# A change to a kernel

A Trainium2 kernel in raw Bass. Each change is traced through the code before it is run; then its result is given, and at the end why.

## The inputs

From the reference program:

~~~python
D_MODEL = 1024
BATCH = 1
SEQ = 128
DEPTH = 2
DEC_BATCH = 1
DEC_SEQ = 128
PAST_LEN = 128
GRID_W = 64
N_EVEN = (DEPTH + 1) // 2
N_ODD = DEPTH // 2
HEAD_DIM = 64
NAT_HEADS = 8
NAT_WIN_H = 8
NAT_WIN_W = 16
DIFF_HEADS = 4
NAT_WIDTH = NAT_HEADS * HEAD_DIM
DIFF_WIDTH = DIFF_HEADS * 2 * HEAD_DIM
EVEN_IN = 3 * NAT_WIDTH + 3 * DIFF_WIDTH
EVEN_OUT = NAT_WIDTH + DIFF_WIDTH
ROPE_THETA = 10000.0
Q_BLOCK = 128
DN_HEADS = 8
DN_DK = 128
DN_DV = 128
DN_QK_WIDTH = DN_HEADS * DN_DK
DN_WIDTH = DN_HEADS * DN_DV
DN_CONV_CH = 2 * DN_QK_WIDTH + DN_WIDTH
DN_CONV = 3
DN_CHUNK = 64
ODD_IN = DN_CONV_CH + 4 * DN_HEADS + DN_WIDTH
N_EXPERTS = 16
N_GROUPS = 4
EXPERTS_PER_GROUP = N_EXPERTS // N_GROUPS
TOP_K = 2
EXPERT_FF = 512
ALPHA = (2 * DEPTH) ** 0.25
BETA = (8 * DEPTH) ** -0.25
EPS = 1e-5
kernel_name = 'nat_diffattn_deltanet_moe_diffusion_step'
F32 = jnp.float32
~~~

The reference program's inputs, by name, type and shape:

~~~text
x_prompt: float32 [1, 128, 1024]
x_sample: float32 [1, 128, 1024]
cache_nat_k: float32 [1, 1, 128, 8, 64]
cache_nat_v: float32 [1, 1, 128, 8, 64]
cache_diff_k: float32 [1, 1, 128, 4, 2, 64]
cache_diff_v: float32 [1, 1, 128, 4, 128]
state_delta: float32 [1, 1, 2, 8, 128, 128]
c: float32 [1, 1024]
c_ctx: float32 [1024]
w_in_even: float32 [1, 1024, 3072]
w_out_even: float32 [1, 1024, 1024]
nat_bias: float32 [1, 8, 15, 31]
diff_lam: float32 [1, 4, 64]
diff_subln: float32 [1, 128]
w_in_odd: float32 [1, 1024, 4128]
conv_odd: float32 [1, 3, 3072]
a_log_odd: float32 [1, 2, 8]
dt_bias_odd: float32 [1, 2, 8]
onorm_odd: float32 [1, 128]
w_out_odd: float32 [1, 1024, 1024]
ada_w: float32 [2, 1024, 6144]
ada_b: float32 [2, 6144]
ln_g: float32 [2, 2, 1024]
ln_b: float32 [2, 2, 1024]
router_w: float32 [1024, 16]
router_b: float32 [16]
moe_wg: float32 [2, 16, 1024, 512]
moe_wu: float32 [2, 16, 1024, 512]
moe_wd: float32 [2, 16, 512, 1024]
~~~

## The kernel

This version passes the check below. Parts that the changes do not touch are left out, as marked.

~~~python
from contextlib import ExitStack
import math
import concourse.bass as bass
from concourse import mybir
P = 128
D = 1024
KC = D // P
T = 256
SLOT = 4096
RING = 6
DEPTH = 2
N_EXP = 16
# ... lines 13 to 20 stand in the diff
LEVELS = 7
# ... lines 22 to 28 left out
for _n, _w in (("ident", 128), ("mean", 128), ("le", 128), ("gt", 128), ("ge", 128), ("lt", 128),
# ... lines 30 to 32 left out
N_CONST = _at
# ... lines 34 to 36 left out
for _n, _w in (("cond", KC * 2), ("ada_b", 192), ("ln_g", 4 * 16), ("ln_b", 4 * 16), ("router", KC * 16),
               ("router_b", 16), ("subln", 1), ("onorm", 1), ("conv", 24 * 3), ("a_log", 16),
               ("dt_bias", 16), ("w_ab", KC * 32)):
# ... lines 40 to 42 left out
def build_program(nc, slots, x_t, consts, even_consts, params, nat_kc, nat_vc, diff_kc, diff_vc, nat_bias, lam_in, state0,
                  y_out, nk_out, nv_out, dk_out, dv_out, st_out):
    ctx = ExitStack()
    with ctx:
        def sb(name, shape):
            return ctx.enter_context(nc.sbuf_tensor(name, shape, F32))
        ring = sb("ring", [P, RING, SLOT])
        res = sb("res", [P, KC, T])
        act_t = sb("act_t", [P, KC, T])
        cst = sb("cst", [P, N_CONST])
        par = sb("par", [P, N_PARAM])
        mod = sb("mod", [P, 192])
# ... lines 55 to 61 stand in the diff
            return cst[:, a:b]
# ... lines 63 to 68 left out
        ident = c_("ident")
        sems = {}
        def S(name):
            if name not in sems:
                sems[name] = ctx.enter_context(nc.semaphore(name))
            return sems[name]
        slot_full = [S(f"slot_full{k}") for k in range(RING)]
        slot_free = [S(f"slot_free{k}") for k in range(RING)]
        mod_v = mod[:, :].rearrange("p (l j c s) -> p l j c s", l=DEPTH, j=6, c=KC)
# ... lines 78 to 85 left out
        cond_t = take(16)
# ... lines 87 to 107 left out
        o_ss = take(16)
# ... lines 109 to 114 stand in the diff
                a_at[0] = 0
            a_at[0] += n
            assert a_at[0] <= 17408, a_at[0]
# ... lines 118 to 162 left out
        for w, f in zip(sets, free_q):
# ... lines 164 to 166 left out
        s0 = act_t[:, :, :].rearrange("p c n -> p (c n)").rearrange("p (d h n) -> p d h n", d=2, h=HEADS)
        def bcast(ap, n):
            return ap.unsqueeze(2).to_broadcast([ap.shape[0], ap.shape[1], n])
# ... lines 170 to 188 stand in the diff
            eng.drain().then_inc(S("phase_done"), 1)
            eng.wait_ge(S("phase_done"), 4 * meet_n[name])
        def at_ring(n0, off=0):
            return (n0 + off) % RING, (n0 + off) // RING
        def wait_slot(eng, n0, off=0, turns=None):
            k, t = at_ring(n0, off)
            if turns is None:
                eng.wait_ge(slot_full[k], 16 * (t + 1))
# ... lines 197 to 221 stand in the diff
            sl = slice(site * 16, site * 16 + 16)
            shift, scale = (mod_v[:, l, j + i].rearrange("p c s -> p (c s)") for i in range(2))
            ch.link(dve.tensor_scalar(scale, scale, 1.0, None, ALU.add))
            ch.link(dve.tensor_tensor(mod_g[:, sl], p_("ln_g")[:, sl], scale, ALU.mult))
            ch.link(dve.tensor_tensor(mod_b[:, sl], p_("ln_b")[:, sl], scale, ALU.mult))
            ch.link(dve.tensor_tensor(mod_b[:, sl], mod_b[:, sl], shift, ALU.add))
        def ln_pe(pe, site):
            for half, (name, src) in enumerate((("ln_mean", res), ("ln_var", act_t))):
                if half == 1:
                    pe.wait_ge(S("ln_sq"), site + 1)
                for c in range(KC):
                    last = pe.matmul(bank[6 + half][:, 0:T], c_("mean"), src[:, c, :], start=(c == 0), stop=(c == KC - 1))
                last.then_inc(S(name), 1)
        def ln_act(act, ch, site):
            act.wait_ge(S("ln_centred"), site + 1)
            act.activation(act_t[:, :, :], res[:, :, :], ACT.Square).then_inc(S("ln_sq"), 1)
# ... lines 238 to 240 left out
            act.activation(t, t, ACT.Exp, scale=-0.5).then_inc(S("ln_rstd"), 1)
        def ln_dve(dve, ch, site):
            dve.wait_ge(S("ln_mean"), site + 1)
            mean = bank[6][:, 0:T].unsqueeze(1).to_broadcast([P, KC, T])
            dve.tensor_tensor(res[:, :, :], res[:, :, :], mean, ALU.subtract).then_inc(S("ln_centred"), 1)
# ... lines 246 to 274 left out
        def second_round(eng, i, n, layer, body, skipped=None):
# ... lines 276 to 281 left out
        def first_slot(eng, i, n, most=2 * T):
# ... lines 283 to 287 left out
        def moe_pe(pe, layer, n0):
# ... lines 289 to 322 left out
            def gate_up_products(n, par, window, wait):
                for m in range(2):
                    k = (n0 + 3 * n + m) % RING
                    if wait:
                        wait_slot(pe, n0, 3 * n + m, wait[0])
# ... lines 328 to 341 left out
            def gate_up(i, n):
                at = first_slot(pe, i, n)
                gate_up_products(n, n % 2, bass.ds(at, P), (i,)).then_inc(S("gu_done"), 1)
                second_round(pe, i, n, L, lambda base: round2(i, n, base))
                pe.wait_ge(S("round2"), nth(i, n) * N_R2 + (N_R2 + 16 * N_R2 * L))
            def round2(i, n, base):
                at = first_slot(pe, i, n, 2 * T - CAP)
                if not (i is None and n == 0):
                    pe.wait_ge(S("he_ready"), nth(i, n) + 16 * L)
                gate_up_products(n, 1 - n % 2, bass.ds(at + CAP, P), None).then_inc(S("round2"), 1)
                wait_slot(pe, n0, 3 * n + 2, i)
# ... lines 353 to 357 left out
            def down(i, n):
                wait_slot(pe, n0, 3 * n + 2, i)
# ... lines 360 to 387 left out
        def moe_act(act, ch, layer, n0):
            L = layer
            act.wait_ge(S("logits"), L + 1)
            act.activation(scores, bank[0][:, 0:32], ACT.Exp, scale=-1.0).then_inc(S("sig_exp"), 1)
            for n in range(4):
                s, q = n // 2, n % 2
                act.wait_ge(S("htok_done"), 4 * L + n + 1)
                act.activation(h_tok[:, s, q * 512:(q + 1) * 512], bank[2 + n][:, :], ACT.Copy).then_inc(S("htok_copied"), 1)
            for c in range(KC):
                act.wait_ge(S("xg_done"), c + 1 + 8 * L)
                act.activation(xg[:, c, 0:512], bank[2 + c % 4][:, :], ACT.Copy).then_inc(S("xg_copied"), 1)
# ... lines 399 to 403 left out
            act.sem_inc(S("y_copied"), 4)
            def silu(i, n):
                act.wait_ge(S("gu_done"), nth(i, n) + (1 + 16 * L))
                act.activation(sg[:, n % 2, :], bank[n % 2][:, :], ACT.Silu).then_inc(S("silu_done"), 1)
                def body(base):
                    act.wait_ge(S("round2"), base + 1)
                    act.activation(sg2, bank[1 - n % 2][:, :], ACT.Silu).then_inc(S("round2"), 1)
                    at = first_slot(act, i, n, 2 * T - CAP)
# ... lines 412 to 417 left out
                for m in range(2):
                    act.sem_inc(slot_free[at_ring(n0, 3 * n + m)[0]], 1)
            def y_copy(i, n):
                at = first_slot(act, i, n)
# ... lines 422 to 427 left out
                act.sem_inc(slot_free[at_ring(n0, 3 * n + 2)[0]], 1)
# ... lines 429 to 441 left out
        def moe_dve(dve, ch, layer, n0):
# ... lines 443 to 524 left out
            def he_product(i, n):
# ... lines 526 to 530 left out
                second_round(dve, i, n, L, body, lambda: dve.sem_inc(S("round2"), N_R2))
# ... lines 532 to 548 left out
        def out_pe(pe, layer, n0):
            for q in range(2):
                k = wait_slot(pe, n0, q)
# ... lines 552 to 559 left out
        def out_dve(dve, ch, layer, n0):
            for q in range(2):
                for b in range(2):
                    dve.wait_ge(S("mix_done"), 4 * layer + 2 * q + b + 1)
                    for o in range(2):
                        for s in range(2):
                            c = 4 * q + 2 * b + o
                            r = res[:, c, s * P:(s + 1) * P]
                            last = dve.scalar_tensor_tensor(r, bank[2 * q + b][:, o * T + s * P:o * T + (s + 1) * P],
                                                            gate_col(layer, 2, c, s), r, ALU.mult, ALU.add)
                dve.sem_inc(slot_free[at_ring(n0, q)[0]], 1)
            ch.link(last)
        BATCHES = [(s, d, hq) for s in range(2) for hq in range(2) for d in range(2)]
        def lev(b2, lv, u):
            return b2 * 2 * (LEVELS - 1) + 2 * (lv - 1) + u + 1
        def delta_pe(pe):
            def tr(i):
# ... lines 577 to 579 left out
                for s in range(2):
# ... lines 581 to 587 stand in the diff
                for c in range(KC):
                    last = pe.matmul(bank[i % 3][:, 0:T], w[:, c, (i % 4) * P:(i % 4 + 1) * P], act_t[:, c, :],
                                     start=(c == 0), stop=(c == KC - 1))
# ... lines 591 to 612 stand in the diff
                last = pe.matmul(bank[7][:, i * 16:i * 16 + 16], c_(m), gv[:, :, d, :], start=True, stop=True)
# ... lines 614 to 616 left out
            for n in range(8):
# ... lines 618 to 620 left out
                for j in range(4):
                    h = 4 * hq + j
                    last = pe.transpose(bank[n % 4][:, j * P:(j + 1) * P],
                                        dqkv[:, s, w * 1024 + h * P:w * 1024 + (h + 1) * P], ident)
# ... lines 625 to 627 left out
            for b2 in range(4):
# ... lines 629 to 643 left out
                for u in range(2):
                    b = 2 * b2 + u
                    w = sets[u]
                    pe.wait_ge(S("xt0_ready"), b + 1)
                    for j in range(4):
# ... lines 649 to 659 stand in the diff
                        if lv == 1:
                            pe.wait_ge(S("x0_copied"), 2 * b2 + u + 1)
                        else:
                            pe.wait_ge(S("x_summed"), lev(b2, lv - 1, u))
# ... lines 664 to 667 left out
                    for u in range(2):
                        w = sets[u]
                        pe.wait_ge(S("ly_copied"), lev(b2, lv, u))
                        if lv == 1:
                            pe.wait_ge(S("at_ready"), 2 * b2 + u + 1)
# ... lines 673 to 680 left out
                for u in range(2):
# ... lines 682 to 684 left out
                    if s == 1:
                        pe.wait_ge(S("s0_in"), 16)
                        pe.wait_ge(S("x_summed"), lev(b2, LEVELS - 2, u))
# ... lines 688 to 721 left out
            for s in range(2):
                pe.wait_ge(S("do_ready"), s + 1)
                for q in range(2):
                    for j in range(4):
                        c = 4 * q + j
                        last = pe.transpose(bank[2 * s + q][:, j * P:(j + 1) * P],
                                            o_d[:, s, c * P:(c + 1) * P], ident)
# ... lines 729 to 731 left out
            out_pe(pe, 1, OOUT0)
        def delta_act(act, ch):
            ab = ab_raw.rearrange("p (s n) -> p s n", s=2)
            for i in range(24):
# ... lines 736 to 739 left out
                    act.wait_ge(S("conv_sum"), i - 2)
# ... lines 741 to 747 stand in the diff
            act.wait_ge(S("conv_sum"), 24)
            act.activation(conv_o[:, 23 % 3], conv_o[:, 23 % 3], ACT.Silu).then_inc(S("conv_done"), 1)
            for q in range(2):
                for s in range(2):
# ... lines 752 to 758 stand in the diff
            act.activation(beta.rearrange("p (s n) -> p s n", s=2), ab[:, :, 16:32], ACT.Exp, scale=-1.0)\
# ... lines 760 to 763 left out
            act.activation(qk_ss, qk_ss, ACT.Exp, scale=-0.5).then_inc(S("qk_rs"), 1)
# ... lines 765 to 767 left out
            for i, (dst, d) in enumerate(((ev, 0), (ev, 1), (kv, 0), (kv, 1))):
# ... lines 769 to 771 left out
            for n in range(8):
                w, s, hq = n // 4, (n // 2) % 2, n % 2
                act.wait_ge(S("qkt_done"), n + 1)
                act.activation(qk_t[:, w, s, 4 * hq:4 * hq + 4, :], bank[n % 4][:, :].rearrange("p (h n) -> p h n", h=4),
                               ACT.Copy).then_inc(S("qkt_copied"), 1)
            for b2 in range(4):
                for u in range(2):
                    b = 2 * b2 + u
# ... lines 780 to 783 left out
                for u in range(2):
                    b = 2 * b2 + u
                    w = sets[u]
                    act.wait_ge(S("x0_done"), b + 1)
# ... lines 788 to 796 stand in the diff
                        act.activation(w["Y"], bank[3 * u][:, :].rearrange("p (h n) -> p h n", h=4), ACT.Copy)\
                           .then_inc(S("ly_copied"), 1)
                for u in range(2):
                    b = 2 * b2 + u
                    s, d, hq = BATCHES[b]
                    if s == 0:
# ... lines 803 to 805 left out
                        act.activation(st_stage[:, u], bank[3 * u + 1][:, :].rearrange("p (h n) -> p h n", h=4), ACT.Copy)\
# ... lines 807 to 809 left out
            act.activation(o_ss, o_ss, ACT.Exp, scale=-0.5).then_inc(S("o_rs"), 1)
            for s in range(2):
                for q in range(2):
                    act.wait_ge(S("dot_done"), 2 * s + q + 1)
                    act.activation(act_t[:, 4 * q:4 * q + 4, s * P:(s + 1) * P],
                                   bank[2 * s + q][:, :].rearrange("p (h n) -> p h n", h=4), ACT.Copy,
                                   scale=p_("onorm")).then_inc(S("dot_copied"), 1)
            act.wait_ge(S("dot_copied"), 4)
            act.sem_inc(S("dot_banks_free"), 1)
        def delta_pool(pool, ch):
# ... lines 820 to 833 left out
            for b2 in range(4):
# ... lines 835 to 850 left out
                for lv in range(LEVELS):
                    for u in range(2):
# ... lines 853 to 855 left out
                        if lv == 0:
                            pool.wait_ge(S("lt_ready"), b + 1)
                            ch.link(pool.tensor_tensor(w["XT"], w["LT"], mask4(lvl[:, d, 0]), ALU.mult))
                            pool.tensor_tensor(w["XT"], w["XT"], mask4(ident), ALU.add).then_inc(S("xt0_ready"), 1)
                        else:
                            if lv >= 2:
                                pool.wait_ge(S("ly_done"), lev(b2, lv - 1, u))
                            pool.tensor_tensor(w["LM"], w["LT"], mask4(lvl[:, d, lv]), ALU.mult).then_inc(S("lm_ready"), 1)
# ... lines 864 to 875 left out
        def delta_dve(dve, ch):
# ... lines 877 to 882 left out
            for i in range(24):
# ... lines 884 to 888 left out
                ch.link(dve.scalar_tensor_tensor(y, z[:, :, 1:129], cw[:, i, 1:2], y, ALU.mult, ALU.add))
# ... lines 890 to 897 stand in the diff
            ch.link(dve.tensor_tensor(xv, ab[:, :, 0:16], p_("dt_bias").unsqueeze(1).to_broadcast([P, 2, 16]), ALU.add))
# ... lines 899 to 906 left out
                              negA.unsqueeze(1).to_broadcast([P, 2, 16]), ALU.mult).then_inc(S("g_ready"), 1)
# ... lines 908 to 913 stand in the diff
                ch.link(dve.tensor_tensor(dsq, qk, qk, ALU.mult))
# ... lines 915 to 928 left out
            for b2 in range(4):
                for u in range(2):
                    b = 2 * b2 + u
# ... lines 932 to 936 left out
                    dve.tensor_tensor(w["AT"], w["DT"], ps(3 * u + 2), ALU.mult).then_inc(S("at_ready"), 1)
# ... lines 938 to 945 stand in the diff
                        if lv < LEVELS - 1:
                            ch.link(dve.tensor_tensor(w["X"], w["X"], ps(3 * u + 2), ALU.add))
                        dve.tensor_tensor(w["XT"], w["XT"], ps(3 * u + 1), ALU.add).then_inc(S("x_summed"), 1)
                        dve.wait_ge(S("x_summed"), lev(b2, lv, u))
                for u in range(2):
                    b = 2 * b2 + u
                    s, d, hq = BATCHES[b]
                    w = sets[u]
                    if s == 1:
# ... lines 955 to 958 left out
                        oo = o_d[:, s, 512 * hq:512 * hq + 512].rearrange("p (h n) -> p h n", h=4)
# ... lines 960 to 964 left out
                    dve.sem_inc(S("xt_final"), 1)
                for u in range(2):
                    b = 2 * b2 + u
# ... lines 968 to 971 left out
                for u in range(2):
                    b = 2 * b2 + u
# ... lines 974 to 976 left out
                    oo = o_d[:, s, 512 * hq:512 * hq + 512].rearrange("p (h n) -> p h n", h=4)
# ... lines 978 to 981 left out
# ... lines 982 to 988 stand in the diff
# ... lines 989 to 991 left out
            for s in range(2):
                oo = o_d[:, s, :].rearrange("p (h n) -> p h n", h=8)
                ch.link(dve.tensor_tensor(oo, oo, bcast(o_ss[:, s * 8:s * 8 + 8], P), ALU.mult))
                dve.tensor_tensor(o_d[:, s, :], o_d[:, s, :], dgate[:, s, :], ALU.mult).then_inc(S("do_ready"), 1)
            out_dve(dve, ch, 1, OOUT0)
        PAIRS = [(kind, s, c) for kind in range(2) for s in range(2) for c in range(4)]
        @block.tensor
# ... lines 999 to 1012 stand in the diff
                for c in range(KC):
# ... lines 1014 to 1019 stand in the diff
                col = (0, 512, 1536, 2048)[wi]
                if n >= 2:
                    pe.wait_ge(S("ht_copied"), n - 1)
                for j in range(4):
                    last = pe.transpose(bank[4 + n % 2][:, j * P:(j + 1) * P], qkv[:, s, col + j * P:col + (j + 1) * P], ident)
# ... lines 1025 to 1030 stand in the diff
                    pe.wait_ge(S("exp_done"), 2 * (p - 1))
                for j in range(2):
                    bk = bank[p % 2 + 6 * j]
# ... lines 1034 to 1036 left out
                    last = pe.matmul(bk[:, 0:P], q, heads_t[r, 2 * kind + 1, s, c, :], start=True, stop=not biased_)
                    if biased_:
                        last = pe.matmul(bk[:, 0:P], ident, bias[:, 2 * c + j, :], start=False, stop=True)
                    if s == 1:
                        cache = nkc if kind == 0 else dkc
                        last = pe.matmul(bk[:, P:2 * P], q, cache[r, c, :], start=True, stop=True)
# ... lines 1043 to 1073 left out
                last.then_inc(S("pv_done"), 1)
# ... lines 1075 to 1088 stand in the diff
                if kind == 1:
                    pe.wait_ge(S("o_normed"), 1)
                for j in range(4):
                    last = pe.transpose(bank[g][:, j * P:(j + 1) * P], o_tok[:, s, kind * 512 + j * P:kind * 512 + (j + 1) * P], ident)
                last.then_inc(S("ot_done"), 1)
            pe.wait_ge(S("ot_copied"), 4)
            out_pe(pe, 0, EOUT0)
# ... lines 1096 to 1098 left out
            moe_pe(pe, 0, MOE0)
# ... lines 1100 to 1106 left out
            moe_pe(pe, 1, MOE1)
# ... lines 1108 to 1110 left out
            for s in range(2):
                for q in range(2):
                    for j in range(4):
                        last = pe.transpose(bank[2 * s + q][:, j * P:(j + 1) * P], res[:, 4 * q + j, s * P:(s + 1) * P], ident)
                    last.then_inc(S("yt_done"), 1)
        @block.scalar
        def _(act):
# ... lines 1118 to 1125 stand in the diff
                q, s = n // 2, n % 2
                if q in (3, 4) and s == 1:
                    continue
                act.wait_ge(S("proj_done"), n + 1)
                dst = qkv[:, s, q * 512:(q + 1) * 512]
                act.activation(dst, bank[n % 4][:, :], ACT.Copy, scale=(0.125 if q in (0, 3) else 1.0))\
                   .then_inc(S("proj_act"), 1)
                act.wait_ge(S("proj_act"), 1 + len([m for m in range(n) if not (m // 2 in (3, 4) and m % 2 == 1)]))
# ... lines 1134 to 1140 stand in the diff
                wi, s = n // 2, n % 2
                act.wait_ge(S("ht_done"), n + 1)
                act.activation(heads_t[:, wi, s], bank[4 + n % 2][:, :].rearrange("p (c n) -> p c n", c=4), ACT.Copy)\
                   .then_inc(S("ht_copied"), 1)
            def ptc(p):
# ... lines 1146 to 1150 left out
                act.activation(probs_t[:, p % 2].rearrange("p j n -> p (j n)")[:, 0:n], bank[2 + p % 2][:, 0:n], ACT.Copy)\
                   .then_inc(S("pt_copied"), 1)
            def oc(g):
                kind, s = g // 2, g % 2
                act.wait_ge(S("pv_done"), 4 * g + 4)
                act.activation(o_tok[:, s, kind * 512:(kind + 1) * 512], bank[4][:, :], ACT.Copy)\
                   .then_inc(S("o_copied"), 1)
            for p in range(18):
                if p < 16:
# ... lines 1160 to 1163 left out
                    for j in range(2):
                        act.wait_ge(S("max_done"), 2 * p + j + 1)
# ... lines 1166 to 1173 stand in the diff
                    oc((p - 2) // 4)
            act.wait_ge(S("o_ms"), 1)
            ch.link(act.activation(rms[:, 0:8], rms[:, 0:8], ACT.Ln))
            act.activation(rms[:, 0:8], rms[:, 0:8], ACT.Exp, scale=-0.5).then_inc(S("o_rms"), 1)
            for g in range(2):
                act.wait_ge(S("ot_done"), g + 1)
                act.activation(act_t[:, 0:4, g * P:(g + 1) * P], bank[g][:, :].rearrange("p (c n) -> p c n", c=4), ACT.Copy)\
                   .then_inc(S("ot_copied"), 1)
            for g in range(2):
                act.wait_ge(S("ot_done"), g + 3)
                act.activation(act_t[:, 4:8, g * P:(g + 1) * P], bank[2 + g][:, :].rearrange("p (c n) -> p c n", c=4),
                               ACT.Copy, scale=sub_g).then_inc(S("ot_copied"), 1)
# ... lines 1186 to 1188 left out
            moe_act(act, ch, 0, MOE0)
# ... lines 1190 to 1196 left out
            moe_act(act, ch, 1, MOE1)
# ... lines 1198 to 1200 left out
            for g in range(4):
                s, q = g // 2, g % 2
                act.wait_ge(S("yt_done"), g + 1)
                act.activation(y_tok[:, s, q * 512:(q + 1) * 512], bank[g][:, :], ACT.Copy).then_inc(S("y_ready"), 1)
        @block.vector
# ... lines 1206 to 1214 stand in the diff
                ch.link(dve.tensor_copy(ln_scaled[:, 64 * i + 48:64 * i + 64], p_(name)[:, 48:64]))
            ch.link(dve.tensor_scalar(sub_g, p_("subln"), 1.0 - (0.8 - 0.6 * math.exp(0.0)), None, ALU.mult))
            dve.wait_ge(S("even_in"), 112)
            lamp = lam_p.rearrange("p (a b n) -> p a b n", a=2, b=2)
# ... lines 1219 to 1230 stand in the diff
                t1 = rope_1.rearrange("p (h n) -> p h n", h=8)
# ... lines 1232 to 1241 left out
                if q == 3:
# ... lines 1243 to 1249 stand in the diff
            def mxp(p):
# ... lines 1251 to 1255 left out
                                      AX, ALU.max, negate=True).then_inc(S("max_done"), 1)
# ... lines 1257 to 1264 stand in the diff
                kind, s, c = PAIRS[q]
# ... lines 1266 to 1285 left out
            for s in range(2):
# ... lines 1287 to 1293 stand in the diff
            meet(dve, "dve")
            ln_dve(dve, ch, 0)
            meet(dve, "dve")
            moe_dve(dve, ch, 0, MOE0)
# ... lines 1298 to 1304 left out
            moe_dve(dve, ch, 1, MOE1)
            meet(dve, "dve")
            ln_dve(dve, ch, 3)
            meet(dve, "dve")
# ... lines 1309 to 1317 stand in the diff
                    sp.dma_start(ring[:, k, :], slots[bass.ds(turn * RING + (RING + k), 1)].rearrange("a p n -> (a p) n")).then_inc(slot_full[k], 16)
        @block.gpsimd
        def _(pool):
            ch = Chain(pool, "pool_step")
# ... lines 1322 to 1336 stand in the diff
            meet(pool, "pool")
# ... lines 1338 to 1351 left out
def shape_constants():
# ... lines 1353 to 1357 left out
    lv = []
# ... lines 1359 to 1375 left out
    out["rank16"] = np.broadcast_to(16.0 - np.arange(16), (P, 16))
    return [np.ascontiguousarray(np.concatenate([np.asarray(out[n], f) for n in names], 1)) for names in (CONST_W, EVEN_W)]
def kernel(**inputs):
    import numpy as np
    import concourse.bacc as bacc
    from concourse.bass_utils import run_bass_kernel_spmd as run
    a = {k: np.asarray(v) for k, v in inputs.items()}
    def rows(w, n):
        k, m = w.shape
        return w.reshape(k // P, P, m // n, n).transpose(2, 1, 0, 3).reshape(m // n, P, (k // P) * n)
    def feat(v):
        v = v.reshape(v.shape[:-1] + (-1, P))
        return np.moveaxis(v, -1, 0)
    def moe_slots(l):
        g = np.stack([np.stack([rows(a["moe_wg"][l, e], FF)[0], rows(a["moe_wu"][l, e], FF)[0],
                                rows(a["moe_wd"][l, e], D)[0]]) for e in range(N_EXP)])
# ... lines 1392 to 1400 stand in the diff
        return np.broadcast_to(v.reshape(1, -1), (P, v.size))
    par = {
        "cond": feat(np.stack([a["c_ctx"], a["c"][0]])).transpose(0, 2, 1).reshape(P, -1),
        "ada_b": np.repeat(feat(a["ada_b"]).reshape(P, 96), 2, axis=1),
        "ln_g": np.repeat(feat(a["ln_g"]).reshape(P, 32), 2, axis=1),
        "ln_b": np.repeat(feat(a["ln_b"]).reshape(P, 32), 2, axis=1),
        "router": rows(a["router_w"], 16)[0],
# ... lines 1408 to 1413 left out
        "w_ab": rows(np.ascontiguousarray(w_odd[:, 3072:3104]), 32)[0],
# ... lines 1415 to 1420 left out
    consts, even_consts = shape_constants()
# ... lines 1422 to 1440 left out
~~~

## The check

Each version is built for the chip and then run in the instruction-level simulator with its race detector on. The run must end, and the outputs must be finite and agree with the reference within bounds. A version can fail by a data race, a semaphore race, a deadlock, NaN or inf, wrong values, a read of memory that it has not written, or a refusal by the build. The simulator fills memory that was never written with NaN and refuses most reads of bytes that still belong to an earlier tile.

## Change 1, to the kernel above

~~~diff
--- before.py
+++ after.py
@@ -13,8 +13,11 @@
 FF = 512
 FC = FF // P
 HEADS = 8
-ADA_A, EIN0, ADA_B, EOUT0, MOE0, OIN0, ADA_C, OOUT0, MOE1, N_SLOTS = 0, 4, 10, 22, 24, 72, 80, 88, 90, 138
-SLOTS_FIRST, SLOTS_EVEN, SLOTS_ODD = 4, 12, 8
+EIN0, EOUT0, MOE0, OIN0, OOUT0, MOE1, N_SLOTS = 4, 22, 24, 72, 88, 90, 138
+ADA_SLOTS = (list(range(4)) + [EIN0 + 2 * q + 1 for q in range(6)] + [EIN0 + 12 + q for q in range(6)]
+             + [OIN0 + 2 * q + 1 for q in range(8)])
+POOL_JOBS = (0, 2, 10, 11, 12, 13, 14)
+ADA_FIRST, ADA_PROJ, ADA_EVEN, N_ADA = 4, 10, 16, 24
 CAP = 128
 ALPHA = (2 * DEPTH) ** 0.25
 EPS = 1e-5
@@ -55,7 +58,8 @@
         small = sb("small", [P, 680])
         arena = sb("arena", [P, 17408])
         flags = ctx.enter_context(nc.sbuf_tensor("flags", [P, 2, N_EXP], mybir.dt.int32))
-        ada_row = sb("ada_row", [2, 512])
+        ones = sb("ones", [P, 1])
+        ada_prod = sb("ada_prod", [P, 512])
         bank = [ctx.enter_context(nc.psum_tensor(f"bank{i}", [P, 512], F32)) for i in range(8)]
         def c_(name):
             a, b = CONST_W[name]
@@ -109,6 +113,7 @@
         ab_raw = take(64)
         rstd = arena[:, 0:T]
         o_d = sb("o_delta", [P, 2, 1024])
+        ada_acc = o_d[:, :, :].rearrange("p b (s n) -> p b s n", s=2)
         a_at = [0]
         def ar(n, reset=False):
             if reset:
@@ -170,19 +175,14 @@
         block = ctx.enter_context(nc.Block())
         class Chain:
             def __init__(self, eng, name):
-                self.eng, self.sem, self.n, self.off = eng, S(name), 0, None
+                self.eng, self.sem, self.n = eng, S(name), 0
             def link(self, ins):
                 ins.then_inc(self.sem, 1)
                 self.n += 1
-                self.eng.wait_ge(self.sem, self.n if self.off is None else self.off + self.n)
-            def enter(self, i, per):
-                self.off = i * per
-                self.mark = self.n
-                self.per = per
-            def leave(self, times):
-                assert self.n - self.mark == self.per, self.n - self.mark
-                self.off = None
-                self.n = self.mark + times * self.per
+                self.eng.wait_ge(self.sem, self.n)
+            def post(self, ins):
+                ins.then_inc(self.sem, 1)
+                self.n += 1
         meet_n = {}
         def meet(eng, name):
             meet_n[name] = meet_n.get(name, 0) + 1
@@ -197,25 +197,53 @@
             else:
                 eng.wait_ge(slot_full[k], turns * 16 + 16 * (t + 1))
             return k
-        def ada_rows(pe, n0, q, job, bk):
-            k = wait_slot(pe, n0, q)
+        def ada_wait(eng, job):
+            eng.wait_ge(S("ada_by_dve"), job + 1)
+            if job in POOL_JOBS:
+                eng.wait_ge(S("ada_by_pool"), POOL_JOBS.index(job) + 1)
+        def ada_part(eng, ch, streams, job, chunks=range(KC)):
+            k, t = at_ring(ADA_SLOTS[job])
             w = ring[:, k, :].rearrange("p (c n) -> p c n", c=KC)
+            if chunks[0] == 0:
+                eng.wait_ge(slot_full[k], 16 * (t + 1))
+                if job >= 2:
+                    eng.wait_ge(S("ada_sums"), job - 1)
+            for c in chunks:
+                for s in streams:
+                    acc, col = ada_acc[:, job % 2, s, :], cond_t[:, 2 * c + s:2 * c + s + 1]
+                    if c == 0:
+                        ins = eng.tensor_scalar(acc, w[:, c, :], col, None, ALU.mult)
+                    elif eng is nc.gpsimd:
+                        ch.link(eng.tensor_scalar(ada_prod[:, :], w[:, c, :], col, None, ALU.mult))
+                        ins = eng.tensor_tensor(acc, acc, ada_prod[:, :], ALU.add)
+                    else:
+                        ins = eng.scalar_tensor_tensor(acc, w[:, c, :], col, acc, ALU.mult, ALU.add)
+                    if c == KC - 1 and s == streams[-1]:
+                        ins.then_inc(S("ada_by_pool" if eng is nc.gpsimd else "ada_by_dve"), 1)
+                    elif c < KC - 1 and s == streams[0] and len(streams) == 2:
+                        ch.post(ins)
+                    else:
+                        ch.link(ins)
+            if 1 in streams and chunks[-1] == KC - 1:
+                ada_wait(eng, job)
+                eng.sem_inc(slot_free[k], 1)
+        def ada_dve(dve, ch, job, chunks=range(KC)):
+            ada_part(dve, ch, (0,) if job in POOL_JOBS else (0, 1), job, chunks)
+        def ada_pool(pool, ch, first, end):
+            for job in range(first, end):
+                if job in POOL_JOBS:
+                    ada_part(pool, ch, (1,), job)
+        def ada_sum(pe, job, bk):
+            ada_wait(pe, job)
             if job >= 1:
                 pe.wait_ge(S("ada_stored"), job)
-            for c in range(KC):
-                last = pe.matmul(bk[0:2, :], cond_t[:, 2 * c:2 * c + 2], w[:, c, :], start=(c == 0), stop=(c == KC - 1))
-            last.then_inc(S("ada_rows"), 1)
-        def ada_columns(pe, job, bk):
-            pe.wait_ge(S("ada_copied"), job + 1)
             for m in range(4):
-                last = pe.transpose(bk[:, 2 * m:2 * m + 2], ada_row[0:2, m * P:(m + 1) * P], ident[0:2, 0:2])
-            last.then_inc(S("ada_columns"), 1)
-        def ada_copy(act, n0, q, job, bk):
-            act.wait_ge(S("ada_rows"), job + 1)
-            act.activation(ada_row[:, :], bk[0:2, :], ACT.Copy).then_inc(S("ada_copied"), 1)
-            act.sem_inc(slot_free[at_ring(n0, q)[0]], 1)
+                for s in range(2):
+                    last = pe.matmul(bk[:, 2 * m + s:2 * m + s + 1], ada_acc[:, job % 2, s, m * P:(m + 1) * P], ones[:, :],
+                                     start=True, stop=True)
+            last.then_inc(S("ada_sums"), 1)
         def ada_store(dve, job, bk):
-            dve.wait_ge(S("ada_columns"), job + 1)
+            dve.wait_ge(S("ada_sums"), job + 1)
             sl = slice(8 * job, 8 * job + 8)
             dve.tensor_tensor(mod[:, sl], bk[:, 0:8], p_("ada_b")[:, sl], ALU.add).then_inc(S("ada_stored"), 1)
         def fold_norm(dve, ch, site, l, j):
@@ -581,7 +609,7 @@
                     last = pe.transpose(bank[4 + i % 2][:, s * P:(s + 1) * P], conv_o[:, i % 3, s, :], ident)
                 last.then_inc(S("tok_done"), 1)
             for i in range(24):
-                k = wait_slot(pe, OIN0, i // 4)
+                k = wait_slot(pe, OIN0, 2 * (i // 4))
                 if i >= 3:
                     pe.wait_ge(S("z_copied"), i - 2)
                 w = ring[:, k, :].rearrange("p (c n) -> p c n", c=KC)
@@ -591,22 +619,26 @@
                 last.then_inc(S("z_done"), 1)
                 if i >= 2:
                     tr(i - 2)
+                if i % 4 == 3 and i >= 7:
+                    ada_sum(pe, ADA_EVEN + i // 4 - 1, bank[6])
             tr(22)
             tr(23)
             pe.wait_ge(S("z_copied"), 24)
             for q in range(2):
-                k = wait_slot(pe, OIN0, 6 + q)
+                k = wait_slot(pe, OIN0, 2 * (6 + q))
                 w = ring[:, k, :].rearrange("p (c n) -> p c n", c=KC)
                 for s in range(2):
                     for c in range(KC):
                         last = pe.matmul(bank[2 * q + s][:, :], act_t[:, c, s * P:(s + 1) * P], w[:, c, :],
                                          start=(c == 0), stop=(c == KC - 1))
                     last.then_inc(S("dg_done"), 1)
+                ada_sum(pe, ADA_EVEN + 5 + q, bank[5])
             for s in range(2):
                 for c in range(KC):
                     last = pe.matmul(bank[6][:, s * 32:s * 32 + 32], act_t[:, c, s * P:(s + 1) * P],
                                      p_("w_ab")[:, c * 32:c * 32 + 32], start=(c == 0), stop=(c == KC - 1))
             last.then_inc(S("ab_done"), 1)
+            ada_sum(pe, N_ADA - 1, bank[5])
             pe.wait_ge(S("g_ready"), 1)
             gv = g_tok.rearrange("p (s d h) -> p s d h", s=2, d=2)
             for i, (m, d) in enumerate((("le", 0), ("ge", 1), ("gt", 0), ("lt", 1))):
@@ -649,11 +681,6 @@
                         last = pe.transpose(bank[3 * u][:, j * P:(j + 1) * P], w["XT"][:, j, :], ident)
                     last.then_inc(S("x0_done"), 1)
                 for lv in range(1, LEVELS):
-                    if lv in (2, 4):
-                        q = 2 * b2 + lv // 2 - 1
-                        ada_rows(pe, ADA_C, q, SLOTS_FIRST + SLOTS_EVEN + q, bank[6])
-                    if lv in (3, 5):
-                        ada_columns(pe, SLOTS_FIRST + SLOTS_EVEN + 2 * b2 + (lv - 1) // 2 - 1, bank[7])
                     for u in range(2):
                         w = sets[u]
                         pe.wait_ge(S("lm_ready"), lev(b2, lv, u))
@@ -741,7 +768,7 @@
                 act.activation(zpad[:, i % 3, :, 1:129], bank[i % 3][:, 0:T].rearrange("p (s n) -> p s n", s=2),
                                ACT.Copy).then_inc(S("z_copied"), 1)
                 if i % 4 == 3:
-                    act.sem_inc(slot_free[at_ring(OIN0, i // 4)[0]], 1)
+                    act.sem_inc(slot_free[at_ring(OIN0, 2 * (i // 4))[0]], 1)
                 if i >= 1:
                     act.wait_ge(S("conv_sum"), i)
                     act.activation(conv_o[:, (i - 1) % 3], conv_o[:, (i - 1) % 3], ACT.Silu).then_inc(S("conv_done"), 1)
@@ -752,7 +779,7 @@
                     act.wait_ge(S("dg_done"), 2 * q + s + 1)
                     act.activation(dgate[:, s, q * 512:(q + 1) * 512], bank[2 * q + s][:, :], ACT.Silu)\
                        .then_inc(S("dg_copied"), 1)
-                act.sem_inc(slot_free[at_ring(OIN0, 6 + q)[0]], 1)
+                act.sem_inc(slot_free[at_ring(OIN0, 2 * (6 + q))[0]], 1)
             act.wait_ge(S("sp_abs"), 1)
             ch.link(act.activation(sp_b, sp_b, ACT.Exp, scale=-1.0))
             act.activation(sp_b, sp_b, ACT.Ln, bias=1.0).then_inc(S("sp_ln"), 1)
@@ -788,9 +815,6 @@
                     act.activation(w["X"], bank[3 * u][:, :].rearrange("p (h n) -> p h n", h=4), ACT.Copy)\
                        .then_inc(S("x0_copied"), 1)
                 for lv in range(1, LEVELS):
-                    if lv in (2, 4):
-                        q = 2 * b2 + lv // 2 - 1
-                        ada_copy(act, ADA_C, q, SLOTS_FIRST + SLOTS_EVEN + q, bank[6])
                     for u in range(2):
                         w = sets[u]
                         act.wait_ge(S("ly_done"), lev(b2, lv, u))
@@ -890,8 +914,15 @@
                 dve.scalar_tensor_tensor(y, z[:, :, 2:130], cw[:, i, 2:3], y, ALU.mult, ALU.add).then_inc(S("conv_sum"), 1)
                 if i >= 3:
                     to_tok(i - 3)
+                ada_dve(dve, ch, ADA_EVEN + i // 4, range(2 * (i % 4), 2 * (i % 4) + 2))
+                if i % 4 == 1 and i >= 9:
+                    ada_store(dve, ADA_EVEN + i // 4 - 2, bank[6])
             for i in range(21, 24):
                 to_tok(i)
+            ada_store(dve, ADA_EVEN + 4, bank[6])
+            for q in range(6, 8):
+                ada_dve(dve, ch, ADA_EVEN + q)
+                ada_store(dve, ADA_EVEN + q - 1, bank[5])
             dve.wait_ge(S("ab_done"), 1)
             ch.link(dve.tensor_copy(ab, bank[6][:, 0:64].rearrange("p (s n) -> p s n", s=2)))
             xv = sp_x.rearrange("p (s n) -> p s n", s=2)
@@ -908,6 +939,7 @@
             ch.link(dve.tensor_scalar(beta, beta, 1.0, None, ALU.add))
             ch.link(dve.reciprocal(beta, beta))
             ch.link(dve.tensor_scalar(nbeta, beta, -1.0, None, ALU.mult))
+            ada_store(dve, N_ADA - 1, bank[5])
             dve.wait_ge(S("tok_copied"), 24)
             for s in range(2):
                 qk = dqkv[:, s, 0:2048]
@@ -938,8 +970,6 @@
                 for u in range(2):
                     dve.wait_ge(S("x0_copied"), 2 * b2 + u + 1)
                 for lv in range(1, LEVELS):
-                    if lv in (3, 5):
-                        ada_store(dve, SLOTS_FIRST + SLOTS_EVEN + 2 * b2 + (lv - 1) // 2 - 1, bank[7])
                     for u in range(2):
                         w = sets[u]
                         dve.wait_ge(S("dx_done"), lev(b2, lv, u))
@@ -982,7 +1012,7 @@
                     if s == 0:
                         dve.wait_ge(S("st_ready"), b + 1)
                     dve.sem_inc(S("batch_end"), 1)
-            dve.wait_ge(S("ada_stored"), SLOTS_FIRST + SLOTS_EVEN + SLOTS_ODD)
+            dve.wait_ge(S("ada_stored"), N_ADA)
             fold_norm(dve, ch, 2, 1, 3)
             for s in range(2):
                 ch.link(dve.tensor_tensor(dsq[:, s * 1024:(s + 1) * 1024], o_d[:, s, :], o_d[:, s, :], ALU.mult))
@@ -999,14 +1029,13 @@
         def _(pe):
             pe.wait_ge(S("params_in"), 16)
             pe.wait_ge(S("consts_in"), 16)
-            pe.wait_ge(S("cond_ready"), 1)
-            for q in range(SLOTS_FIRST):
-                ada_rows(pe, ADA_A, q, q, bank[q % 2])
-                ada_columns(pe, q, bank[2 + q % 2])
+            pe.wait_ge(S("ones_set"), 1)
+            for q in range(ADA_FIRST):
+                ada_sum(pe, q, bank[6])
             meet(pe, "pe")
             for n in range(12):
                 q, s = n // 2, n % 2
-                k = wait_slot(pe, EIN0, q)
+                k = wait_slot(pe, EIN0, 2 * q)
                 w = ring[:, k, :].rearrange("p (c n) -> p c n", c=KC)
                 if n >= 4:
                     pe.wait_ge(S("proj_copied"), n - 3)
@@ -1014,6 +1043,9 @@
                     last = pe.matmul(bank[n % 4][:, :], act_t[:, c, s * P:(s + 1) * P], w[:, c, :],
                                      start=(c == 0), stop=(c == KC - 1))
                 last.then_inc(S("proj_done"), 1)
+                if s == 1 and q >= 1:
+                    ada_sum(pe, ADA_FIRST + q - 1, bank[6])
+            ada_sum(pe, ADA_PROJ - 1, bank[6])
             pe.wait_ge(S("proj_copied"), 12)
             for n in range(8):
                 wi, s = n // 2, n % 2
@@ -1025,6 +1057,7 @@
                 last.then_inc(S("ht_done"), 1)
             pe.wait_ge(S("ht_copied"), 8)
             pe.wait_ge(S("even_in"), 112)
+            pe.wait_ge(S("ada_stored"), ADA_PROJ)
             def sc(p):
                 kind, s, c = PAIRS[p]
                 if p >= 2:
@@ -1075,14 +1108,12 @@
             for p in range(18):
                 if p < 16:
                     sc(p)
-                if p < SLOTS_EVEN:
-                    ada_rows(pe, ADA_B, p, SLOTS_FIRST + p, bank[5])
                 if 1 <= p < 17:
                     pt(p - 1)
                 if p >= 2:
                     pv(p - 2)
-                if p < SLOTS_EVEN:
-                    ada_columns(pe, SLOTS_FIRST + p, bank[5])
+                if p % 2 == 1 and 3 <= p < 15:
+                    ada_sum(pe, ADA_PROJ + (p - 3) // 2, bank[5])
             for g in range(4):
                 kind, s = g // 2, g % 2
                 pe.wait_ge(S("o_copied"), 4)
@@ -1118,8 +1149,8 @@
             ch = Chain(act, "act_step")
             act.wait_ge(S("params_in"), 16)
             act.activation(cond_t, p_("cond"), ACT.Silu).then_inc(S("cond_ready"), 1)
-            for q in range(SLOTS_FIRST):
-                ada_copy(act, ADA_A, q, q, bank[q % 2])
+            act.wait_ge(S("x_in"), 16)
+            act.activation(res[:, :, :], act_t[:, :, :], ACT.Copy, scale=ALPHA).then_inc(S("alpha_x"), 1)
             meet(act, "act")
             act.activation(lam_w[:, 0:2], lam_w[:, 0:2], ACT.Exp).then_inc(S("lam_exp"), 1)
             for n in range(12):
@@ -1134,7 +1165,7 @@
                 act.wait_ge(S("proj_copied"), n) if n else None
                 act.sem_inc(S("proj_copied"), 1)
                 if s == 1:
-                    act.sem_inc(slot_free[at_ring(EIN0, q)[0]], 1)
+                    act.sem_inc(slot_free[at_ring(EIN0, 2 * q)[0]], 1)
                 if s == 0 and q in (1, 2, 4, 5):
                     act.sem_inc(S("kv_out_ready"), 1)
             for n in range(8):
@@ -1166,8 +1197,6 @@
                         act.activation(probs[:, p % 2, j, 0:nk], bank[p % 2 + 6 * j][:, 0:nk], ACT.Exp,
                                        bias=mx[:, 2 * p + j:2 * p + j + 1],
                                        accum_out=sums[:, 2 * p + j:2 * p + j + 1]).then_inc(S("exp_done"), 1)
-                if p < SLOTS_EVEN:
-                    ada_copy(act, ADA_B, p, SLOTS_FIRST + p, bank[5])
                 if 1 <= p < 17:
                     ptc(p - 1)
                 if p >= 2 and (p - 2) % 4 == 3:
@@ -1206,9 +1235,14 @@
         def _(dve):
             ch = Chain(dve, "dve_step")
             dve.wait_ge(S("params_in"), 16)
-            for q in range(SLOTS_FIRST):
-                ada_store(dve, q, bank[2 + q % 2])
-            dve.wait_ge(S("ada_stored"), SLOTS_FIRST)
+            dve.memset(ones[:, :], 1.0).then_inc(S("ones_set"), 1)
+            dve.wait_ge(S("cond_ready"), 1)
+            for q in range(ADA_FIRST):
+                ada_dve(dve, ch, q)
+                if q >= 1:
+                    ada_store(dve, q - 1, bank[6])
+            ada_store(dve, ADA_FIRST - 1, bank[6])
+            dve.wait_ge(S("ada_stored"), ADA_FIRST)
             ch.link(dve.tensor_scalar(mod_v[:, 0, 1], mod_v[:, 0, 1], 1.0, None, ALU.add))
             for i, name in enumerate(("ln_g", "ln_b")):
                 ch.link(dve.tensor_scalar(ln_scaled[:, 64 * i:64 * i + 48], p_(name)[:, 0:48], ALPHA, None, ALU.mult))
@@ -1219,12 +1253,17 @@
             ch.link(dve.tensor_tensor(rope_1[:, 0:128].rearrange("p (a n) -> p a n", a=2), lamp[:, :, 0], lamp[:, :, 1], ALU.mult))
             ch.link(dve.tensor_reduce(lam_w[:, 0:2], rope_1[:, 0:128].rearrange("p (a n) -> p a n", a=2), AX, ALU.add))
             dve.wait_ge(S("x_in"), 16)
-            dve.wait_ge(S("pool_step"), 1)
+            dve.wait_ge(S("alpha_x"), 1)
             av = act_t[:, :, :].rearrange("p c (s n) -> p (c s) n", s=2)
             ch.link(dve.tensor_tensor(av, av, bcast(mod_v[:, 0, 1].rearrange("p c s -> p (c s)"), P), ALU.mult))
             ch.link(dve.tensor_tensor(av, av, bcast(mod_v[:, 0, 0].rearrange("p c s -> p (c s)"), P), ALU.add))
             meet(dve, "dve")
-            for q in (3, 4):
+            for q in range(6):
+                ada_dve(dve, ch, ADA_FIRST + q)
+                if q >= 1:
+                    ada_store(dve, ADA_FIRST + q - 1, bank[6])
+                if q not in (3, 4):
+                    continue
                 n = 2 * q + 1
                 dve.wait_ge(S("proj_done"), n + 1)
                 src = bank[n % 4][:, :].rearrange("p (h a b n) -> p h a b n", h=8, a=2, b=2)
@@ -1243,7 +1282,8 @@
                     ch.link(dve.tensor_scalar(dst, dst, 0.125, None, ALU.mult))
                 dve.wait_ge(S("proj_copied"), n)
                 dve.sem_inc(S("proj_copied"), 1)
-                dve.sem_inc(slot_free[at_ring(EIN0, q)[0]], 1)
+                dve.sem_inc(slot_free[at_ring(EIN0, 2 * q)[0]], 1)
+            ada_store(dve, ADA_PROJ - 1, bank[6])
             dve.wait_ge(S("lam_exp"), 1)
             ch.link(dve.tensor_tensor(lam_w[:, 2:3], lam_w[:, 1:2], lam_w[:, 0:1], ALU.subtract))
             ch.link(dve.tensor_scalar(lam_w[:, 3:4], lam_w[:, 2:3], -(0.8 - 0.6 * math.exp(0.0)), None, ALU.add))
@@ -1257,8 +1297,10 @@
             for p in range(17):
                 if p < 16:
                     mxp(p)
-                if 1 <= p <= SLOTS_EVEN:
-                    ada_store(dve, SLOTS_FIRST + p - 1, bank[5])
+                if p < 12:
+                    ada_dve(dve, ch, ADA_PROJ + p // 2, range(4 * (p % 2), 4 * (p % 2) + 4))
+                if p % 2 == 0 and 4 <= p < 16:
+                    ada_store(dve, ADA_PROJ + (p - 4) // 2, bank[5])
                 if p < 1:
                     continue
                 q = p - 1
@@ -1287,7 +1329,7 @@
                 oh = o_tok[:, s, 512:1024].rearrange("p (h n) -> p h n", h=4)
                 ch.link(dve.tensor_tensor(oh, oh, bcast(rms[:, 4 * s:4 * s + 4], P), ALU.mult))
             dve.sem_inc(S("o_normed"), 1)
-            dve.wait_ge(S("ada_stored"), SLOTS_FIRST + SLOTS_EVEN)
+            dve.wait_ge(S("ada_stored"), ADA_EVEN)
             fold_norm(dve, ch, 0, 0, 3)
             fold_norm(dve, ch, 1, 1, 0)
             out_dve(dve, ch, 0, EOUT0)
@@ -1309,9 +1351,10 @@
         @block.sync
         def _(sp):
             sp.dma_start(par[:, :], params).then_inc(S("params_in"), 16)
-            sp.dma_start(cst[:, :], consts).then_inc(S("consts_in"), 16)
             for k in range(RING):
                 sp.dma_start(ring[:, k, :], slots[k]).then_inc(slot_full[k], 16)
+                if k == ADA_FIRST - 1:
+                    sp.dma_start(cst[:, :], consts).then_inc(S("consts_in"), 16)
             with sp.Fori(0, N_SLOTS // RING - 1) as turn:
                 for k in range(RING):
                     sp.wait_ge(slot_free[k], turn + 1)
@@ -1322,15 +1365,17 @@
             pool.dma_start(act_t[:, :, :], x_t).then_inc(S("x_in"), 16)
             for dst, src in ((nkc, nat_kc), (nvc, nat_vc), (dkc, diff_kc), (dvc, diff_vc), (bias, nat_bias), (lam_p, lam_in), (even_c, even_consts)):
                 pool.dma_start(dst, src).then_inc(S("even_in"), 16)
-            pool.wait_ge(S("x_in"), 16)
-            ch.link(pool.tensor_scalar(res[:, :, :], act_t[:, :, :], ALPHA, None, ALU.mult))
+            pool.wait_ge(S("cond_ready"), 1)
+            ada_pool(pool, ch, 0, ADA_FIRST)
             pool.wait_ge(S("even_in"), 112)
             pool.wait_ge(S("consts_in"), 16)
             ch.link(pool.tensor_tensor(bias, bias, ec_("window").unsqueeze(1).to_broadcast([P, 8, P]), ALU.add))
             meet(pool, "pool")
+            ada_pool(pool, ch, ADA_FIRST, ADA_PROJ)
             pool.wait_ge(S("kv_out_ready"), 4)
             for w, out in ((1, nk_out), (2, nv_out), (4, dk_out), (5, dv_out)):
                 pool.dma_start(out, qkv[:, 0, w * 512:(w + 1) * 512]).then_inc(S("out_done"), 16)
+            ada_pool(pool, ch, ADA_PROJ, ADA_EVEN)
             pool.wait_ge(S("out_done"), 64)
             meet(pool, "pool")
             ln_pool(pool, ch, 0)
@@ -1392,9 +1437,15 @@
         return g.reshape(3 * N_EXP, P, SLOT)
     w_odd = a["w_in_odd"][0]
     ada = np.concatenate([rows(a["ada_w"][l], 512) for l in range(DEPTH)], 0)
-    slots = np.concatenate([ada[0:4], rows(a["w_in_even"][0], 512), ada[4:16], rows(a["w_out_even"][0], 512), moe_slots(0),
-                            rows(np.concatenate([w_odd[:, :3072], w_odd[:, 3104:]], 1), 512), ada[16:24],
-                            rows(a["w_out_odd"][0], 512), moe_slots(1)], 0)
+    order = {}
+    for at, block in ((MOE0, moe_slots(0)), (MOE1, moe_slots(1)), (EOUT0, rows(a["w_out_even"][0], 512)),
+                      (OOUT0, rows(a["w_out_odd"][0], 512))):
+        order.update({at + i: w for i, w in enumerate(block)})
+    for at, block in ((EIN0, rows(a["w_in_even"][0], 512)),
+                      (OIN0, rows(np.concatenate([w_odd[:, :3072], w_odd[:, 3104:]], 1), 512))):
+        order.update({at + 2 * i: w for i, w in enumerate(block)})
+    order.update(dict(zip(ADA_SLOTS, ada)))
+    slots = np.stack([order[i] for i in range(N_SLOTS)])
     x = np.stack([a["x_prompt"][0], a["x_sample"][0]])
     x_t = np.ascontiguousarray(x.reshape(2, P, KC, P).transpose(3, 2, 0, 1).reshape(P, KC, T))
     def rep(v):
~~~

### Trace

1. The hunks in order.
   - Constants: a new slot map, `ADA_SLOTS`, `POOL_JOBS`, job bounds 4, 10, 16, 24.
   - Buffers: `ada_row` goes; `ones` [P,1] and `ada_prod` [P,512] come; `ada_acc` is a view of `o_d`.
   - `Chain`: `enter`/`leave` go, `post` comes.
   - Helpers: `ada_part` (DVE, Pool), `ada_sum` (PE), `ada_store` waits on `ada_sums`.
   - `delta_pe`, `delta_act`, `delta_dve`: the odd projection uses even offsets from OIN0; jobs 16 to 23 move here on banks 6 and 5; old code in the levels goes.
   - PE, ACT, DVE even phase: jobs 0 to 9 on bank 6, jobs 10 to 15 on bank 5; ACT computes `res`.
   - SP: `consts` loads after slot 3. Pool: `res` goes, three `ada_pool` calls come.
   - Host: `slots` reordered.

2. Slot map. ADA_SLOTS is 0..3, then 5,7,..,15, then 16..21, then 73,75,..,87: 24 entries. EIN takes 4,6,..,14 and OIN 72,74,..,86. EOUT0=22, MOE0=24, OOUT0=88 and MOE1=90 meet without gap or overlap. N_SLOTS=138=23*6. The host's `order` uses the same positions, so every index is filled once.

3. Arithmetic. `rows` gives w[k, c, n]; `acc` sums w times cond column 2c+s. `par["cond"]` is transposed to (c, s), so the column is right. `ada_sum` uses an `acc` slice of 128 columns as lhsT and `ones` as rhs, giving [128,1] at column 2m+s. `ada_store` writes `mod[8*job + 2m+s]`, which is the (c s) order with c=4*(job%2)+m. Each matmul starts and ends its own group; a `start` clears bits in the bank, not data (the Trainium skill, PSUM page), so eight separate columns stand.

4. Chain inside `ada_part`. With two streams, c<7: s=0 posts, s=1 links, and its wait counts both, so c+1 reads finished sums. At c=7, s=0 links and s=1 raises `ada_by_dve`. With one stream every earlier chunk links. On Pool, `ada_prod` is linked before the add, and the add is linked before the next product. Could the next job overwrite `ada_prod` under the final add? Pool ends with `ada_wait`, which waits for its own `ada_by_pool`. Closed.

5. Reuse of `acc`. Job j≥2 waits `ada_sums >= j-1`, meaning job j-2 has been summed: the same j%2 half. PE waits for both engines before summing. The slot is freed only after `ada_wait` covers both readers. `cond_t` is written by ACT before `cond_ready`, awaited by DVE and Pool. `ones` is written before `ones_set`. Each is written before its first read.

6. First phase. DVE does job 0, job 1, store 0, job 2 (needs sums≥1), and so on. PE sums q after stored≥q. Pool does 0 and 2, then meets. POOL_JOBS indices give pool counts 1 and 2. All reach the meet. SP needs slot 0 freed for slot 6; Pool frees slots 0 and 2, DVE 1 and 3.

7. `res` on ACT. `alpha_x` follows the read of `act_t`; DVE waits `alpha_x >= 1` before modifying `act_t`. ACT waits `x_in`. The removed wait on `pool_step` goes with the removed Pool instruction.

8. Projection, run by hand. After n=3 PE sums job 4; after n=5, 7, 9, 11 jobs 5, 6, 7, 8; then 9. DVE q=3: job 7 needs sums≥6, store 6 needs sums≥7 (after n=7), then rope on n=7. PE n=11 needs `proj_copied >= 8`, which includes DVE's n=7; DVE has only waited on sums through n=7 by then. DVE q=4: store 7 waits for PE after n=9; n=9 needs only `proj_copied>=6`, all from ACT. q=5: store 8 waits for the sum after n=11. No cycle. Slot 10 needs slot 4 (ACT), 11 needs 5 (DVE job 4), 15 needs 9 (job 6): all earlier.

9. Banks there. Projection uses 0..3, transposes 4 and 5, sums 6. Scores use 0, 1, 6, 7: does `sc(0)` collide with store 9? `pe.wait_ge(S("ada_stored"), ADA_PROJ)` closes it.

10. Attention. DVE does halves of job 10+p//2 for p<12. PE sums job 10 at p=3, job 15 at p=13. DVE stores job 10 at p=4, job 15 at p=14. DVE p=4, job 12, needs sums≥11, PE's p=3, which precedes `sc(4)`; `mxp(4)` reads those scores. The sum of job 10 in PE p=3 needs DVE through p=1 and Pool's job 10. Pool's wait `kv_out_ready >= 4` is met during projection. PE p=13 needs stored≥15, DVE p=12. All stored by `ADA_EVEN`=16 before `fold_norm`.

11. Delta. DVE i does chunks 2*(i%4) and the next, of job 16+i//4. PE sums 16 at i=7, 17 at i=11, 20 at i=23; DVE stores 16 at i=9, 19 at i=21, 20 after the loop. Job 18 (i=8) needs sums≥17, PE's i=7; the conv of i=8 needs a later PE trip anyway. PE i=11 needs stored≥17, DVE i=9. Jobs 21, 22, 23 follow on bank 5. Slot 85 needs slots through 79 freed (job 19); slot 87 needs 81 (job 20). No cycle.

12. Bank 5 at job 21: `tr(23)` writes bank 4+23%2=5 and DVE's `to_tok(23)` drains it. Does `ada_sum(21)` overwrite it early? PE waits `ada_stored >= 21`, raised by `ada_store(ADA_EVEN + 4)`, which DVE issues after `to_tok(23)`. VectorE is strict FIFO (the Trainium skill, PSUM page), and the next operation does not start until the pipe empties unless a hold is absent (VectorE page). The order thus rests on DVE finishing in order, with no direct wait on `tok_copied` 24. The earlier read of PSUM comes before the later instruction's completion on an in-order engine; a detector that wants a direct wait would flag it. The lines of `to_tok` are left out. This is a residual risk, not a shown fault.

13. Bank 6: the `w_ab` matmul follows `ada_sum(21)`, whose wait covers store 20, so bank 6 is free. Job 23 on bank 5 is stored before DVE normalises q and k; b2=0 products depend on that work, again through DVE order.

14. `o_d` alias. `ada_store(N_ADA - 1)` waits `ada_sums >= 24` before the printed DVE writes of `o_d`, so all reads of `acc` are over. Other names for `o_d`, and any use of `enter`, lie in left-out lines.

15. Operands and space. Pool touches only SBUF; `ada_prod` replaces `ada_row` at 2048 bytes per partition, and growth is `ones`. `eng is nc.gpsimd` rests on the block passing that object.

16. Finding. No cycle, stale read or wrong index appears. The riskiest new access is PE's write of bank 5 for job 21, closed by `pe.wait_ge(S("ada_stored"), job)` with DVE's in-order queue. The forecast is a pass, with a bank 5 data race as the main alternative.

Verdict before the run: it passes the check (chance of passing: 66 in 100).

### Result

The version passed the check.

## Why change 1 passed

A near version failed with a semaphore race:

~~~text
SemaphoreRace: Pool (I-9050) waits for semaphore $116 ada_acc1 >= 1, which can be met by DVE (I-6820) (incremented it to 1) and also by Pool (I-9047) (incremented it to 2): on hardware the wait may pass after either.
~~~

From that version to this one (the hunks that bear on the fault; one other is left out):

~~~diff
--- before.py
+++ after.py
@@ -206,4 +198,8 @@
                 eng.wait_ge(slot_full[k], turns * 16 + 16 * (t + 1))
             return k
+        def ada_wait(eng, job):
+            eng.wait_ge(S("ada_by_dve"), job + 1)
+            if job in POOL_JOBS:
+                eng.wait_ge(S("ada_by_pool"), POOL_JOBS.index(job) + 1)
         def ada_part(eng, ch, streams, job, chunks=range(KC)):
             k, t = at_ring(ADA_SLOTS[job])
@@ -223,13 +219,12 @@
                     else:
                         ins = eng.scalar_tensor_tensor(acc, w[:, c, :], col, acc, ALU.mult, ALU.add)
-                    if c == KC - 1:
-                        ins.then_inc(S(f"ada_acc{s}"), 1)
-                    elif s == streams[0] and len(streams) == 2:
+                    if c == KC - 1 and s == streams[-1]:
+                        ins.then_inc(S("ada_by_pool" if eng is nc.gpsimd else "ada_by_dve"), 1)
+                    elif c < KC - 1 and s == streams[0] and len(streams) == 2:
                         ch.post(ins)
                     else:
                         ch.link(ins)
             if 1 in streams and chunks[-1] == KC - 1:
-                for s in range(2):
-                    eng.wait_ge(S(f"ada_acc{s}"), job + 1)
+                ada_wait(eng, job)
                 eng.sem_inc(slot_free[k], 1)
         def ada_dve(dve, ch, job, chunks=range(KC)):
@@ -240,6 +235,5 @@
                     ada_part(pool, ch, (1,), job)
         def ada_sum(pe, job, bk):
-            for s in range(2):
-                pe.wait_ge(S(f"ada_acc{s}"), job + 1)
+            ada_wait(pe, job)
             if job >= 1:
                 pe.wait_ge(S("ada_stored"), job)
@@ -1064,4 +1058,5 @@
             pe.wait_ge(S("ht_copied"), 8)
             pe.wait_ge(S("even_in"), 112)
+            pe.wait_ge(S("ada_stored"), ADA_PROJ)
             def sc(p):
                 kind, s, c = PAIRS[p]
~~~

The change could most easily have broken in the completion count of stream 1. That stream is summed by Pool for the jobs in `POOL_JOBS` and by DVE for the others.

The version keeps one semaphore per producer: `ins.then_inc(S("ada_by_pool" if eng is nc.gpsimd else "ada_by_dve"), 1)`. `ada_wait` asks for `job + 1` from DVE, which takes part in every job. For Pool jobs it also asks for `POOL_JOBS.index(job) + 1`. Each count therefore rises on one engine, in job order.

The near version raised `ada_acc1` from both engines, through `S(f"ada_acc{s}")`, and waited for `job + 1`. In the message Pool waits for `ada_acc1 >= 1`. DVE raised it to 1 and Pool to 2. The message names no jobs; likely DVE's was job 1, which it sums alone, and Pool's was job 0. The wait for job 0 could then pass on DVE's increment. Likewise `ada_sum` on PE could have passed before Pool's last add (not run).

The rule comes from the message: a wait must not be satisfiable by either of two unordered increments. The added `pe.wait_ge(S("ada_stored"), ADA_PROJ)` guards bank 6 separately; the near version's run stopped at the semaphore race and shows nothing about it.

The trace in hindsight. The forecast was right. Steps 4 to 6 decided the case: they follow `ada_by_dve`, `ada_by_pool` and the Pool counts 1 and 2. They never ask whether one semaphore is raised by two engines, the risk that the near version met. Step 16 ranks bank 5 first instead.

Step 12 rested on the left-out `to_tok`, and steps 13 and 14 partly on left-out lines. Step 15 left `eng is nc.gpsimd` open; the pass settles it, since otherwise `ada_by_pool` would never rise, and PE waits for it on job 0. The pass also ends step 12's doubt for the simulator, though not for the chip.

To carry over. When a job's work is split between two engines for some jobs and done by one for others, list who increments each completion semaphore. Check that no wait's count can be reached by another job's increment from the other engine.
